# A change to a kernel

A Trainium2 kernel in Tile for eight cores. Each change is traced through the code before it is run; then its result is given, and at the end why.

## The inputs

From the reference program:

~~~python
D_MODEL = 1024
BATCH = 1
SEQ = 512
DEPTH = 1
PLE_DIM = 256
SB_HEADS = 8
SB_HEAD_DIM = 64
SB_BLOCK = 128
RET_HEADS = 8
RET_QK_DIM = 64
RET_V_DIM = 128
RET_CHUNK = 128
ROPE_BASE = 10000.0
D_FF = 2816
CONV_WIDTH = 3
EPS = 1e-6
SB_W = SB_HEADS * SB_HEAD_DIM
RET_QK_W = RET_HEADS * RET_QK_DIM
RET_V_W = RET_HEADS * RET_V_DIM
IN_SPLITS = (SB_W, SB_W, SB_W, RET_QK_W, RET_QK_W, RET_V_W, RET_V_W, D_MODEL, D_MODEL)
D_IN = SB_W * 3 + RET_QK_W * 2 + RET_V_W * 2 + D_MODEL * 2
kernel_name = "hybrid_stickbreak_retention_convglu_ple"
_drawn_inputs = setup_float32
def setup_float32(seed: int = 0) -> dict:
    key = jax.random.key(0)
    ks = jax.random.split(key, 20)
    def nrm(k, shape, fan_in):
        return jax.random.normal(k, shape, jnp.float32) * (fan_in ** -0.5)
    def gain(k, shape):
        return 1.0 + 0.1 * jax.random.normal(k, shape, jnp.float32)
    L = DEPTH
    return {
        "x": jax.random.normal(ks[0], (BATCH, SEQ, D_MODEL), jnp.float32),
        "p": jax.random.normal(ks[1], (DEPTH, BATCH, SEQ, PLE_DIM), jnp.float32),
        "g_mix": gain(ks[2], (L, D_MODEL)),
        "w_in": nrm(ks[3], (L, D_MODEL, D_IN), D_MODEL),
        "sb_q_gain": gain(ks[4], (L, SB_HEADS, SB_HEAD_DIM)),
        "sb_k_gain": gain(ks[5], (L, SB_HEADS, SB_HEAD_DIM)),
        "ret_norm_gain": gain(ks[6], (L, RET_HEADS, RET_V_DIM)),
        "w_branch_sb": nrm(ks[7], (L, SB_W, D_MODEL), SB_W),
        "w_branch_ret": nrm(ks[8], (L, RET_V_W, D_MODEL), RET_V_W),
        "w_out": nrm(ks[9], (L, D_MODEL, D_MODEL), D_MODEL),
        "g_ffn": gain(ks[10], (L, D_MODEL)),
        "w_up": nrm(ks[11], (L, D_MODEL, 2 * D_FF), D_MODEL),
        "conv_w": nrm(ks[12], (L, CONV_WIDTH, D_FF), CONV_WIDTH),
        "conv_b": 0.02 * jax.random.normal(ks[13], (L, D_FF), jnp.float32),
        "w_down": nrm(ks[14], (L, D_FF, D_MODEL), D_FF),
        "g_ple": gain(ks[15], (L, D_MODEL)),
        "w_ple_gate": nrm(ks[16], (L, D_MODEL, D_MODEL), D_MODEL),
        "w_ple_proj": nrm(ks[17], (L, PLE_DIM, D_MODEL), PLE_DIM),
    }
def setup_float32(seed=0):
    import zlib
    import numpy as np
    out = dict(_drawn_inputs(seed))
    spreads = {}
    factors = {'sb_q_gain': 3.773, 'sb_k_gain': 3.613, 'conv_b': 6.035, 'g_ple': 3.797}
    for name, (base, spread) in spreads.items():
        noise = np.random.default_rng([zlib.crc32(name.encode()), seed]).standard_normal(out[name].shape)
        drawn = base * np.exp(spread * noise) if base else spread * noise
        out[name] = __import__('jax').numpy.asarray(drawn.astype(out[name].dtype))
    for name, factor in factors.items():
        out[name] = (out[name] * factor).astype(out[name].dtype)
    return out
def setup_inputs():
    return {k: jnp.asarray(v).astype(jnp.bfloat16) for k, v in setup_float32(0).items()}
~~~

## The kernel

This version passes the check below.

~~~python
import contextlib
import numpy as np
import ml_dtypes
from concourse import mybir
import concourse.bass as bass
from concourse.libnrt import PhysicalAddress, get_dma_mask_from_physical, logical_to_physical_core_id
G = [list(range(8))]
AF = mybir.ActivationFunctionType
OP = mybir.AluOpType
BF = mybir.dt.bfloat16
F32 = mybir.dt.float32
I32 = mybir.dt.int32
EPS = 1e-6
def input_shard_spec():
    return {}
def _rot():
    half = 32
    inv = 10000.0 ** (-np.arange(half) * 2.0 / 64)
    t = np.arange(512)
    ang = (t[None, :].astype(np.float32) * inv[:, None].astype(np.float32)).astype(np.float64)
    cos, sin = np.cos(ang), np.sin(ang)
    tab = np.zeros((8, 128, 2, 512))
    for h in range(8):
        lg = np.log1p(-np.exp2(-5.0 - h))
        gq = np.exp((t - 256.0) * lg)
        gk = np.exp(-(t - 256.0) * lg) * 0.125
        for o, g in ((0, gq), (64, gk)):
            tab[h, o:o + 32, 0] = cos * g
            tab[h, o + 32:o + 64, 0] = cos * g
            tab[h, o:o + 32, 1] = sin * g
            tab[h, o + 32:o + 64, 1] = -sin * g
    return tab.reshape(8 * 128, 1024).astype(ml_dtypes.bfloat16)
def kernel(tc, ins, outs):
    nc = tc.nc
    out = outs[0]
    pid = nc.partition_id()
    r_dram = nc.inline_tensor(_rot(), name="k_rot")
    x = ins["x"][0]
    wi = ins["w_in"][0].rearrange("(k p) c -> p k c", p=128)
    ds = bass.ds
    ENG = mybir.EngineType
    with tc.sbuf_pool(name="sb", bufs=1) as P, tc.sbuf_pool(name="wk", bufs=1) as W, tc.psum_pool(
        name="ps", bufs=1
    ) as PS, tc.manual_schedule(engines={ENG.PE, ENG.Activation, ENG.DVE, ENG.Pool, ENG.SP}):
        def psum(n, bank, shape=(128, 512), dt=F32):
            return PS.tile(list(shape), dt, name=n, tag=f"bank{bank}")
        def after(dma, inst):
            tc.add_manual_dep(
                dma.ins, inst.ins.name,
                mybir.DependencyInfo(mybir.DependencyClass.Sync, mybir.DependencyReason.DATA),
                reason="load order",
            )
        r_gt = P.tile([128, 8, 2, 64], BF, name="r_gt")
        r_yr = P.tile([128, 8, 64], BF, name="r_yr")
        r_ys = P.tile([128, 9, 64], BF, name="r_ys")
        NP = 4
        r_h = [P.tile([128, 8, 2, 64], BF, name=f"r_h{a}") for a in range(NP)]
        r_rs = P.tile([128, 8, 64], F32, name="r_rs")
        r_d = [P.tile([128, 8, n_, 32], BF, name=f"r_d{i}") for i, n_ in enumerate((4, 4, 4, 4))]
        r_o = P.tile([128, 2, 8, 256], BF, name="r_o")
        shared = [r_gt, r_yr, r_ys, *r_h, r_rs, *r_d, r_o]
        with contextlib.ExitStack() as stack:
            nsem = [0]
            def send(o, s, wait=None, **kw):
                i = nsem[0]
                cc = ccs[0]
                inc = cc.remote_dma_broadcast_einops(o, s, remote_sem=cc.sems[i], **kw)
                if wait is not None:
                    cc.wait_inc(cc.sems[i], inc, acquire=[wait])
                    nsem[0] += 1
                return inc
            gmr = P.tile([8, 128], BF, name="gmr")
            vec = P.tile([18, 128], BF, name="vec")
            cvb = P.tile([4, 352], BF, name="cvb")
            nc.scalar.preload_act_table_set("natural_log_exp_and_others")
            nc.scalar.dma_start(out=gmr[:], in_=ins["g_mix"][0].rearrange("(a b) -> a b", b=128))
            xt = P.tile([128, 4, 1024], BF, name="xt", tag="xt")
            for i in range(4):
                nc.sync.dma_start(out=xt[:, i, :], in_=x[i * 128:(i + 1) * 128, :])
            wqk = P.tile([128, 8, 128], BF, name="wqk")
            nc.sync.dma_start(out=wqk[:, :, 0:64], in_=wi[:, :, ds(pid * 64, 64)])
            nc.sync.dma_start(out=wqk[:, :, 64:128], in_=wi[:, :, ds(pid * 64 + 512, 64)])
            wqr = P.tile([128, 8, 128], BF, name="wqr")
            nc.sync.dma_start(out=wqr[:, :, 0:64], in_=wi[:, :, ds(pid * 64 + 1536, 64)])
            nc.sync.dma_start(out=wqr[:, :, 64:128], in_=wi[:, :, ds(pid * 64 + 2048, 64)])
            wv = P.tile([128, 8, 192], BF, name="wv")
            nc.sync.dma_start(out=wv[:, :, 64:192], in_=wi[:, :, ds(pid * 128 + 2560, 128)])
            nc.sync.dma_start(out=wv[:, :, 0:64], in_=wi[:, :, ds(pid * 64 + 1024, 64)])
            rot = P.tile([128, 2, 512], BF, name="rot")
            nc.sync.dma_start(out=rot[:].rearrange("p a b -> p (a b)"), in_=r_dram[ds(pid * 128, 128), :])
            wg = P.tile([128, 8, 128], BF, name="wg")
            nc.sync.dma_start(out=wg[:], in_=wi[:, :, ds(pid * 128 + 3584, 128)])
            xm = P.tile([64, 1024], BF, name="xm")
            nc.sync.dma_start(out=xm[:], in_=x[ds(pid * 64, 64), :])
            pm = P.tile([64, 256], BF, name="pm")
            nc.sync.dma_start(out=pm[:], in_=ins["p"][0, 0][ds(pid * 64, 64), :])
            wgt = P.tile([128, 8, 256], BF, name="wgt")
            nc.sync.dma_start(out=wgt[:], in_=wi[:, :, ds(pid * 256 + 4608, 256)])
            wbr = P.tile([128, 8, 1024], BF, name="wbr", tag="wbr")
            br = ins["w_branch_ret"][0].rearrange("(k p) c -> p k c", p=128)
            for i in range(4):
                nc.sync.dma_start(out=wbr[:, i * 2:i * 2 + 2, :], in_=br[:, i * 2:i * 2 + 2, :])
            wbs = P.tile([128, 4, 1024], BF, name="wbs", tag="wbs")
            bs = ins["w_branch_sb"][0].rearrange("(k p) c -> p k c", p=128)
            for i in range(2):
                nc.sync.dma_start(out=wbs[:, i * 2:i * 2 + 2, :], in_=bs[:, i * 2:i * 2 + 2, :])
            wo = P.tile([128, 8, 1024], BF, name="wo")
            wo_d = ins["w_out"][0].rearrange("(k p) c -> p k c", p=128)
            def oload(i):
                return nc.sync.dma_start(out=wo[:, :, i * 256:i * 256 + 256], in_=wo_d[:, :, i * 256:i * 256 + 256])
            for i in range(3):
                oload(i)
            zt = P.tile([128, 512], BF, name="zt")
            nc.vector.memset(zt[:], 0.0)
            eps = P.tile([128, 1], F32, name="eps")
            nc.vector.memset(eps[:], EPS)
            mhalf = P.tile([128, 1], F32, name="mhalf")
            nc.vector.memset(mhalf[:], -0.5)
            mhalf = P.tile([128, 1], F32, name="mhalf")
            nc.vector.memset(mhalf[:], -0.5)
            ident = P.tile([128, 128], BF, name="ident")
            def select(t, val, op, fill, sg=1):
                nc.gpsimd.memset(t[:], val)
                nc.gpsimd.affine_select(
                    out=t[:], in_=t[:], compare_op=op, fill=fill, base=0, pattern=[[-sg, 128]], channel_multiplier=sg,
                )
            def const(n):
                return P.tile([128, 128], BF, name=n)
            select(ident, 1.0, OP.is_equal, 0.0)
            nc.gpsimd.dma_start(out=vec[16:17, 0:64], in_=ins["sb_q_gain"][0][ds(pid, 1), :])
            nc.gpsimd.dma_start(out=vec[16:17, 64:128], in_=ins["sb_k_gain"][0][ds(pid, 1), :])
            nc.gpsimd.dma_start(out=vec[17:18, :], in_=ins["ret_norm_gain"][0][ds(pid, 1), :])
            nc.gpsimd.dma_start(out=vec[0:8, :], in_=ins["g_ffn"][0].rearrange("(a b) -> a b", b=128))
            nc.gpsimd.dma_start(out=vec[8:16, :], in_=ins["g_ple"][0].rearrange("(a b) -> a b", b=128))
            c_blk, c_mneg, c_tri, c_nid, c_cm, c_perm = [const("c" + n) for n in ("blk", "mneg", "tri", "nid", "cm", "perm")]
            c_none, c_o128, c_o1024 = [const("c" + n) for n in ("none", "o128", "o1024")]
            nc.vector.memset(c_blk[:], 0.0)
            nc.vector.memset(c_blk[0:64, 0:64], 1.0 / 64)
            nc.vector.memset(c_blk[64:128, 64:128], 1.0 / 64)
            nc.vector.memset(c_none[:], -1.0)
            nc.vector.memset(c_o128[:], 1.0 / 128)
            nc.vector.memset(c_o1024[:], 1.0 / 1024)
            nc.vector.memset(c_perm[:], 0.0)
            select(c_mneg, 0.0, OP.is_gt, -30000.0, -1)
            select(c_tri, -1.0, OP.is_gt, 0.0)
            select(c_nid, -1.0, OP.is_equal, 0.0)
            select(c_cm, 1.0, OP.is_ge, 0.0, -1)
            for r_, c_ in ((32, 0), (0, 32), (96, 64), (64, 96)):
                nc.gpsimd.tensor_copy(c_perm[r_:r_ + 32, c_:c_ + 32], ident[r_:r_ + 32, r_:r_ + 32])
            nc.gpsimd.dma_start(out=cvb[0:3, :], in_=ins["conv_w"][0][:, ds(pid * 352, 352)])
            nc.gpsimd.dma_start(out=cvb[3:4, :], in_=ins["conv_b"][:, ds(pid * 352, 352)])
            abt = []
            for b in range(3):
                ab = W.tile([128, 514], BF, name="ab", bufs=3)
                nc.gpsimd.memset(ab[:, 0:2], 0.0)
                abt.append(ab)
            nc.gpsimd.memset(r_o[:], 0.0)
            cc = stack.enter_context(
                tc.collective(replica_groups=G, shared_outs=[t[:] for t in shared], sems=15)
            )
            ccs = [cc]
            wm = psum("wm", 0)
            for _ in range(5):
                nc.tensor.matmul(wm[:], lhsT=zt[:, 0:128], rhs=zt[:], start=True, stop=True)
            hT = P.tile([128, 8, 512], BF, name="hT", tag="hT")
            vp = psum("vp", 1, (128, 64), BF)
            nc.tensor.transpose(vp[:, 0:8], gmr[:], ident[0:8, 0:8])
            gm = P.tile([128, 8], F32, name="gm")
            nc.vector.tensor_copy(gm[:], vp[:, 0:8])
            ss4 = P.tile([128, 4], F32, name="ss4")
            def sumsq(i):
                junk = W.tile([128, 1024], BF, name="junk", bufs=2)
                nc.scalar.activation(junk[:], xt[:, i, :], AF.Square, accum_out=ss4[:, i:i + 1])
            def tr(i, hf):
                tp = psum("tp", (2 + i * 2 + hf) % 8, (128, 512), BF)
                for k in range(4):
                    kk = hf * 4 + k
                    nc.tensor.transpose(tp[:, k * 128:k * 128 + 128], xt[:, i, kk * 128:kk * 128 + 128], ident[:])
                if i >= 2 and hf == 1:
                    for k in range(4):
                        nc.scalar.mul(hT[:, 4 + k, i * 128:i * 128 + 128], tp[:, k * 128:k * 128 + 128], gm[:, 4 + k:5 + k])
                else:
                    nc.vector.tensor_tensor(
                        out=hT[:, hf * 4:hf * 4 + 4, i * 128:i * 128 + 128],
                        in0=tp[:].rearrange("p (k t) -> p k t", k=4),
                        in1=gm[:, hf * 4:hf * 4 + 4].unsqueeze(2).to_broadcast([128, 4, 128]),
                        op=OP.mult,
                    )
            sumsq(0)
            tr(0, 0)
            tr(0, 1)
            sumsq(1)
            for i in range(1, 4):
                tr(i, 0)
                tr(i, 1)
            sumsq(2)
            junk = W.tile([128, 1024], BF, name="junk", bufs=2)
            nc.vector.tensor_tensor_reduce(
                out=junk[:], in0=xt[:, 3, :], in1=xt[:, 3, :], scale=1.0, scalar=0.0,
                op0=OP.mult, op1=OP.add, accum_out=ss4[:, 3:4],
            )
            def projk(t, w, lo, hi, ks):
                for k in ks:
                    nc.tensor.matmul(t[0:hi - lo, :], lhsT=w[:, k, lo:hi], rhs=hT[:, k, :], start=(k == 0), stop=(k == 7))
            def projh(t, w, hf):
                for k in range(8):
                    nc.tensor.matmul(t[:, hf * 256:hf * 256 + 256], lhsT=w[:, k, :], rhs=hT[:, k, hf * 256:hf * 256 + 256], start=(k == 0), stop=(k == 7))
            p_qk = psum("p_qk", 2)
            projh(p_qk, wqk, 0)
            projh(p_qk, wqk, 1)
            ln4 = P.tile([128, 4], F32, name="ln4")
            r4 = P.tile([128, 4], F32, name="r4")
            nc.scalar.activation(ln4[:], ss4[:], AF.Ln, bias=eps[:], scale=1.0 / 1024)
            nc.scalar.activation(r4[:], ln4[:], AF.Exp, scale=-0.5)
            e4 = P.tile([128, 4], BF, name="e4")
            nc.vector.tensor_scalar(out=e4[:], in0=ss4[:], scalar1=EPS / 1024, scalar2=EPS * EPS, op0=OP.mult, op1=OP.add)
            rhi = P.tile([128, 4], BF, name="rhi")
            nc.vector.tensor_copy(rhi[:], r4[:])
            sq = W.tile([128, 512], BF, name="sq")
            nc.scalar.activation(sq[:], p_qk[:], AF.Square)
            p_qr = psum("p_qr", 4)
            projh(p_qr, wqr, 0)
            rbp = psum("rbp", 3)
            for i in range(4):
                nc.tensor.matmul(rbp[:, i * 128:i * 128 + 128], lhsT=rhi[:, i:i + 1].to_broadcast([128, 128]), rhs=ident[:], start=True, stop=True)
            rb = P.tile([128, 512], F32, name="rb")
            nc.vector.tensor_copy(rb[:], rbp[:])
            msq = psum("msq", 6)
            nc.tensor.matmul(msq[:], lhsT=c_blk[:], rhs=sq[:], start=True, stop=False)
            for i in range(4):
                nc.tensor.matmul(msq[:, i * 128:i * 128 + 128], lhsT=e4[:, i:i + 1].to_broadcast([128, 128]), rhs=ident[:], start=False, stop=(i == 3))
            lnq = W.tile([128, 512], F32, name="lnq", tag="ln")
            nc.scalar.activation(lnq[:], msq[:], AF.Ln)
            rsq = W.tile([128, 512], F32, name="rsq", tag="rs")
            nc.scalar.activation(rsq[:], lnq[:], AF.Exp, scale=-0.5)
            nc.scalar.preload_act_table_set("softplus")
            projh(p_qr, wqr, 1)
            pq = W.tile([128, 512], BF, name="pq")
            t1 = W.tile([128, 512], BF, name="t1")
            t2 = W.tile([128, 512], BF, name="t2")
            nc.vector.tensor_tensor(out=pq[:], in0=p_qr[:], in1=rb[:], op=OP.mult)
            nc.vector.tensor_tensor(out=t1[:], in0=pq[:], in1=rot[:, 0, :], op=OP.mult)
            nc.vector.tensor_tensor(out=t2[:], in0=pq[:], in1=rot[:, 1, :], op=OP.mult)
            vv = P.tile([128, 4, 192], BF, name="vv")
            pvs = [psum("pv", 7), None]
            def vproj(t):
                for k in range(8):
                    nc.tensor.matmul(
                        pvs[t // 2][:, (t % 2) * 192:(t % 2) * 192 + 192], lhsT=hT[:, k, t * 128:t * 128 + 128], rhs=wv[:, k, :],
                        start=(k == 0), stop=(k == 7),
                    )
            def vevac(i2):
                nc.vector.tensor_tensor(
                    out=vv[:, i2 * 2:i2 * 2 + 2, :], in0=pvs[i2][:, 0:384].rearrange("p (a b) -> p a b", a=2),
                    in1=r4[:, i2 * 2:i2 * 2 + 2].unsqueeze(2).to_broadcast([128, 2, 192]), op=OP.mult,
                )
            vproj(0)
            vproj(1)
            vp2 = psum("vp2", 5, (128, 64), BF)
            nc.tensor.transpose(vp2[:, 0:18], vec[:], ident[0:18, 0:18])
            vt = P.tile([128, 18], F32, name="vt")
            nc.vector.tensor_copy(vt[:], vp2[:, 0:18])
            g_ffn, g_ple = vt[:, 0:8], vt[:, 8:16]
            qkg = P.tile([128, 2], F32, name="qkg")
            nc.vector.tensor_scalar(out=qkg[0:64, 0:1], in0=vt[0:64, 16:17], scalar1=0.125, scalar2=None, op0=OP.mult)
            nc.vector.tensor_copy(qkg[64:128, 0:1], vt[64:128, 16:17])
            pr = psum("pr", 3)
            nc.tensor.matmul(pr[:], lhsT=ident[:], rhs=t1[:], start=True, stop=False)
            nc.tensor.matmul(pr[:], lhsT=c_perm[:], rhs=t2[:], start=False, stop=True)
            pvs[1] = psum("pv", 4)
            vproj(2)
            vproj(3)
            rq = P.tile([64, 512], BF, name="rq")
            rk = P.tile([64, 512], BF, name="rk")
            nc.vector.tensor_copy(rk[:], pr[64:128, :])
            nc.scalar.copy(rq[:], pr[0:64, :])
            vevac(0)
            qn = P.tile([64, 512], BF, name="qn")
            kn = P.tile([64, 512], BF, name="kn")
            for h in (slice(256, 512), slice(0, 256)):
                nc.vector.scalar_tensor_tensor(out=kn[:, h], in0=p_qk[64:128, h], scalar=qkg[64:128, 0:1], in1=rsq[64:128, h], op0=OP.mult, op1=OP.mult)
                nc.vector.scalar_tensor_tensor(out=qn[:, h], in0=p_qk[0:64, h], scalar=qkg[0:64, 0:1], in1=rsq[0:64, h], op0=OP.mult, op1=OP.mult)
            S = P.tile([128, 4, 512], BF, name="S")
            sps = []
            for j in range(4):
                n = 512 - 128 * j
                sp_ = psum("s", (5, 6, 7, 3)[j])
                sps.append(sp_)
                nc.tensor.matmul(sp_[:, 0:n], lhsT=rk[:, j * 128:j * 128 + 128], rhs=rq[:, 128 * j:], start=True, stop=True)
                if n > 128:
                    nc.scalar.copy(S[:, j, 128 * j + 128:], sp_[:, 128:n])
            vevac(1)
            for j in range(4):
                nc.vector.tensor_tensor(out=S[:, j, 128 * j:128 * j + 128], in0=sps[j][:, 0:128], in1=c_cm[:], op=OP.mult)
            segs = [(0, 0, 512), (1, 0, 384), (2, 0, 256), (3, 256, 384)]
            z23, z1, z0 = psum("z23", 0), psum("z1", 1), psum("z0", 2)
            zb = [z0, z1, z23, z23]
            def zmm(j):
                _, a, b = segs[j]
                nc.tensor.matmul(zb[j][:, a:b], lhsT=kn[:, j * 128:j * 128 + 128], rhs=qn[:, 128 * j:], start=True, stop=False)
                nc.tensor.matmul(zb[j][:, a:a + 128], lhsT=ident[:], rhs=c_mneg[:], start=False, stop=True)
            for j in (3, 2, 1, 0):
                zmm(j)
            yr = psum("yr", 4)
            for j in range(4):
                nc.tensor.matmul(yr[:, 128 * j:], lhsT=vv[:, j, 64:192], rhs=S[:, j, 128 * j:], start=(j == 0), stop=(j == 3))
            spt = [P.tile([128, 512], BF, name="sp0"), P.tile([128, 384], BF, name="sp1"), P.tile([128, 384], BF, name="sp2")]
            snt = [P.tile([128, 512], BF, name="sn0"), P.tile([128, 384], BF, name="sn1"), P.tile([128, 384], BF, name="sn2")]
            sof = lambda tl, j, a, b: (tl[2][:, 256 + a:256 + b] if j == 3 else tl[j][:, a:b])
            for j in (2, 1, 0):
                n = (512, 384, 384)[j]
                nc.scalar.activation(spt[j][:], zb[j][:, 0:n], AF.Softplus)
                nc.scalar.activation(snt[j][:], zb[j][:, 0:n], AF.Softplus, scale=-1.0)
            nc.scalar.preload_act_table_set("exp_and_others")
            yrs = W.tile([128, 512], F32, name="yrs")
            nc.vector.tensor_copy(yrs[:], yr[:])
            sqr = W.tile([128, 512], BF, name="sqr", tag="sq")
            nc.vector.tensor_tensor(out=sqr[:], in0=yrs[:], in1=yr[:], op=OP.mult)
            p_g = psum("p_g", 5)
            projk(p_g, wg, 0, 128, range(5))
            msr = psum("msr", 6)
            nc.tensor.matmul(msr[:], lhsT=c_o128[:], rhs=sqr[:], start=True, stop=True)
            projk(p_g, wg, 0, 128, range(5, 8))
            mse = W.tile([128, 512], F32, name="mse", tag="ln")
            nc.vector.tensor_scalar(out=mse[:], in0=msr[:], scalar1=EPS, scalar2=None, op0=OP.add)
            rsr = W.tile([128, 512], F32, name="rsr", tag="rs")
            nc.gpsimd.tensor_tensor(out=rsr[:], in0=mse[:], in1=mhalf[:].to_broadcast([128, 512]), op=OP.pow)
            rg5 = P.tile([128, 1], F32, name="rg5")
            nc.vector.tensor_scalar(out=rg5[:], in0=vt[:, 17:18], scalar1=0.5, scalar2=None, op0=OP.mult)
            g05 = P.tile([128, 8], F32, name="g05")
            nc.vector.tensor_scalar(out=g05[:], in0=g_ffn, scalar1=0.5, scalar2=None, op0=OP.mult)
            gr = W.tile([128, 512], BF, name="gr")
            nc.vector.tensor_tensor(out=gr[:], in0=p_g[:], in1=rb[:], op=OP.mult)
            A = P.tile([128, 4, 512], BF, name="A")
            wps = {}
            def wmm(j):
                n = 512 - 128 * j
                w_ = wps[j] = psum("w", (6, 0, 2, 1)[j])
                nc.tensor.matmul(w_[:, 0:n], lhsT=c_nid[:], rhs=sof(snt, j, 0, n), start=True, stop=False)
                nc.tensor.matmul(w_[:, 0:n], lhsT=c_tri[:], rhs=sof(spt, j, 0, n), start=False, stop=(j == 3))
                for j2 in range(j + 1, 4):
                    o = 128 * (j2 - j)
                    nc.tensor.matmul(w_[:, o:n], lhsT=c_none[:], rhs=sof(spt, j2, 0, n - o), start=False, stop=(j2 == 3))
            def aexp(j):
                nc.scalar.activation(A[:, j, 128 * j:], wps[j][:, 0:512 - 128 * j], AF.Exp)
            for j in (3, 2, 1, 0):
                wmm(j)
            aexp(3)
            aexp(2)
            thg = W.tile([128, 512], BF, name="thg", tag="pq")
            nc.scalar.activation(thg[:], gr[:], AF.Tanh, scale=0.5)
            aexp(1)
            aexp(0)
            yn = W.tile([128, 512], BF, name="yn", tag="t2")
            gsl = W.tile([128, 512], BF, name="gsl", tag="t1")
            nc.vector.scalar_tensor_tensor(out=yn[:], in0=yrs[:], scalar=rg5[:], in1=rsr[:], op0=OP.mult, op1=OP.mult)
            nc.vector.scalar_tensor_tensor(out=gsl[:], in0=thg[:], scalar=1.0, in1=gr[:], op0=OP.add, op1=OP.mult)
            s_yr = P.tile([128, 8, 64], BF, name="s_yr")
            nc.vector.tensor_tensor(out=s_yr[:].rearrange("p a b -> p (a b)"), in0=yn[:], in1=gsl[:], op=OP.mult)
            send(r_yr[:], s_yr[:], r_yr[:], rearrange="R p S f -> S p R f")
            s_gt = P.tile([128, 2, 8, 64], BF, name="s_gt")
            for b in range(2):
                pg = psum("pgt", (7, 3)[b])
                projk(pg, wgt, b * 128, b * 128 + 128, range(8))
                gts = W.tile([128, 512], BF, name="gts", bufs=2)
                nc.vector.tensor_tensor(out=gts[:], in0=pg[:], in1=rb[:], op=OP.mult)
                last_g = nc.scalar.activation(s_gt[:, b, :, :].rearrange("p a b -> p (a b)"), gts[:], AF.Tanh, scale=0.5)
                n_gt = send(r_gt[:, :, b, :], s_gt[:, b], rearrange="R p S f -> S p R f")
            cc.wait_inc(cc.sems[nsem[0]], 2 * n_gt, acquire=[r_gt[:]])
            nsem[0] += 1
            ysb = psum("ysb", 1)
            for j in range(4):
                nc.tensor.matmul(ysb[0:64, 128 * j:], lhsT=vv[:, j, 0:64], rhs=A[:, j, 128 * j:], start=(j == 0), stop=(j == 3))
            s_ys = P.tile([64, 8, 64], BF, name="s_ys")
            nc.vector.tensor_copy(s_ys[:].rearrange("p a b -> p (a b)"), ysb[0:64, :])
            n1 = send(r_ys[0:64, 1:9, :], s_ys[:], rearrange="R p S f -> S p R f")
            n2 = send(r_ys[64:128, 0:8, :], s_ys[:], rearrange="R p S f -> S p R f")
            cc.wait_inc(cc.sems[nsem[0]], n1 + n2, acquire=[r_ys[:]])
            nsem[0] += 1
            pxm = psum("pxm", 7, (128, 8, 64), BF)
            for k in range(8):
                nc.tensor.transpose(pxm[:, k, :], xm[:, k * 128:k * 128 + 128], ident[0:64, 0:64])
            after(oload(3), last_g)
            xTm = P.tile([128, 8, 64], F32, name="xTm")
            xTg = P.tile([128, 8, 64], F32, name="xTg")
            nc.vector.tensor_copy(xTm[:], pxm[:])
            nc.gpsimd.tensor_tensor(out=xTg[:], in0=xTm[:], in1=g_ffn.unsqueeze(2).to_broadcast([128, 8, 64]), op=OP.mult)
            wup_d = ins["w_up"][0].rearrange("(k p) c -> p k c", p=128)
            wa = P.tile([128, 8, 352], BF, name="wa")
            wu = P.tile([128, 8, 352], BF, name="wu")
            def wload(w_, off, i):
                return nc.sync.dma_start(out=w_[:, i * 4:i * 4 + 4, :], in_=wup_d[:, i * 4:i * 4 + 4, ds(pid * 352 + off, 352)])
            wload(wa, 0, 0)
            wload(wa, 0, 1)
            gtv = r_gt[:].rearrange("p r b f -> p (r b) f")
            mr = W.tile([128, 8, 64], BF, name="mr", tag="ln")
            msb = W.tile([128, 8, 64], BF, name="msb", tag="rs")
            mg = W.tile([128, 8, 64], BF, name="mg")
            def branch(t, w_, src, n_k, c0, gw):
                for c in range(gw):
                    cc_ = c0 + c
                    for k in range(n_k):
                        nc.tensor.matmul(t[:, c, :], lhsT=w_[:, k, cc_ * 128:cc_ * 128 + 128], rhs=src(k), start=(k == 0), stop=(k == n_k - 1))
            for g_ in range(2):
                pb = psum("pbr", (2, 3)[g_], (128, 4, 64))
                branch(pb, wbr, lambda k: r_yr[:, k, :], 8, g_ * 4, 4)
                h = slice(g_ * 4, g_ * 4 + 4)
                nc.vector.scalar_tensor_tensor(out=mr[:, h], in0=gtv[:, 8 + g_ * 4:12 + g_ * 4, :], scalar=1.0, in1=pb[:], op0=OP.add, op1=OP.mult)
            pbs = []
            for i in range(4):
                pbs.append(psum("pbs", (7, 5, 6, 3)[i], (128, 2, 64)))
                branch(pbs[i], wbs, lambda k: r_ys[:, 2 * k + 1, :], 4, i * 2, 2)
            def m1(i):
                h = slice(i * 2, i * 2 + 2)
                nc.vector.scalar_tensor_tensor(out=msb[:, h], in0=gtv[:, h], scalar=1.0, in1=pbs[i][:], op0=OP.add, op1=OP.mult)
            def m2(a, b):
                h = slice(a * 2, b * 2)
                nc.vector.tensor_tensor(out=mg[:, h], in0=msb[:, h], in1=mr[:, h], op=OP.add)
            m1(0)
            m1(1)
            m2(0, 2)
            m1(2)
            m2(2, 3)
            m1(3)
            m2(3, 4)
            s_h = P.tile([128, 8, 64], BF, name="s_h")
            x2T = P.tile([128, 8, 64], F32, name="x2T")
            sq2 = W.tile([128, 8, 64], BF, name="sq2")
            nc.scalar.preload_act_table_set("natural_log_exp_and_others")
            for q in range(4):
                po = psum("po", (4, 0, 1, 2)[q], (128, 2, 64))
                h = slice(q * 2, q * 2 + 2)
                for c in range(2):
                    cc_ = q * 2 + c
                    for k in range(8):
                        nc.tensor.matmul(po[:, c, :], lhsT=wo[:, k, cc_ * 128:cc_ * 128 + 128], rhs=mg[:, k, :], start=(k == 0), stop=(k == 7))
                for c in range(2):
                    cc_ = q * 2 + c
                    nc.vector.scalar_tensor_tensor(out=s_h[:, cc_, :], in0=po[:, c, :], scalar=g05[:, cc_:cc_ + 1], in1=xTg[:, cc_, :], op0=OP.mult, op1=OP.add)
                send(r_h[q][:], s_h[:, h, :], r_h[q][:], repeat="R p c f -> S p R c f")
                l_x2 = nc.vector.scalar_tensor_tensor(out=x2T[:, h], in0=po[:], scalar=0.5, in1=xTm[:, h], op0=OP.mult, op1=OP.add)
                nc.scalar.activation(sq2[:, h], x2T[:, h], AF.Square)
            after(wload(wu, 2816, 0), l_x2)
            pcv = psum("pcv", 3, (128, 12), BF)
            for i, (lo, hi) in enumerate(((0, 128), (128, 256), (256, 352))):
                nc.tensor.transpose(pcv[0:hi - lo, i * 4:i * 4 + 4], cvb[:, lo:hi], ident[0:4, 0:4])
            ppt = psum("ppt", 6, (128, 2, 64), BF)
            for k in range(2):
                nc.tensor.transpose(ppt[:, k, :], pm[:, k * 128:k * 128 + 128], ident[0:64, 0:64])
            cvt = P.tile([128, 12], F32, name="cvt")
            nc.vector.tensor_copy(cvt[:, 0:8], pcv[:, 0:8])
            nc.vector.tensor_copy(cvt[0:96, 8:12], pcv[0:96, 8:12])
            pT = P.tile([128, 2, 64], BF, name="pT")
            nc.vector.tensor_copy(pT[:], ppt[:])
            blks = [(0, 128), (128, 256), (256, 352)]
            pu = {}
            def bank(nm):
                if nm not in pu:
                    n = 256 if nm == "y" else 512
                    pu[nm] = psum(f"up_{nm}", {"a0": 3, "a1": 7, "x": 5, "u0": 4, "u1": 0, "y": 1}[nm], (128, n // 64, 64))
                return pu[nm]
            def up(nm, ps_):
                t, w, (lo, hi) = bank(nm), wa if nm[0] == "a" else wu, blks[int(nm[1])]
                for k in ks_of(ps_):
                    nc.tensor.matmul(t[:], lhsT=w[:, k, lo:hi], rhs=r_h[k // 2][:, :, k % 2, :], start=(k == 0), stop=(k == 7))
            def ks_of(ps_):
                return [2 * q + i for q in ps_ for i in range(2)]
            def up_x(ps_):
                t = bank("x")
                for k in ks_of(ps_):
                    for i in range(4):
                        w = wa[:, k, 256 + i * 32:288 + i * 32] if i < 3 else wu[:, k, 320:352]
                        nc.tensor.matmul(t[i * 32:i * 32 + 32], lhsT=w, rhs=r_h[k // 2][:, :, k % 2, :], start=(k == 0), stop=(k == 7))
            def up_y():
                t = bank("y")
                for k in range(8):
                    for i in range(2):
                        nc.tensor.matmul(t[i * 64:i * 64 + 64], lhsT=wu[:, k, 256:320], rhs=r_h[k // 2][:, i * 4:i * 4 + 4, k % 2, :], start=(k == 0), stop=(k == 7))
            up("a0", [0])
            up("a1", [0])
            pm2 = psum("pm2", 6)
            for k in range(8):
                nc.tensor.matmul(pm2[:, 0:64], lhsT=c_o1024[:], rhs=sq2[:, k, :], start=(k == 0), stop=(k == 7))
            ln2 = W.tile([128, 64], F32, name="ln2")
            nc.scalar.activation(ln2[:], pm2[:, 0:64], AF.Ln, bias=eps[:])
            s_rs = P.tile([128, 64], F32, name="s_rs")
            l_rs = nc.scalar.activation(s_rs[:], ln2[:], AF.Exp, scale=-0.5)
            send(r_rs[:], s_rs[:], r_rs[:], repeat="R p f -> S p R f")
            after(wload(wu, 2816, 1), l_rs)
            nc.scalar.preload_act_table_set("gelu_apprx_tanh_and_others")
            up("a0", [1, 2, 3])
            up("a1", [1, 2, 3])
            rsv = r_rs[:].rearrange("p a b -> p (a b)")
            wd = P.tile([128, 3, 1024], BF, name="wd")
            wpp = P.tile([128, 2, 1024], BF, name="wpp", tag="xt")
            wpg = P.tile([128, 8, 1024], BF, name="wpg", tag="wbr")
            act = [P.tile([128, 512], BF, name=f"act{b}") for b in range(3)]
            c0s = [W.tile([128, 512], F32, name="c0", bufs=3) for _ in range(3)]
            def rows(b):
                return blks[b][1] - blks[b][0]
            def wcol(b, j):
                return cvt[0:rows(b), b * 4 + j:b * 4 + j + 1]
            def flat(t):
                return t.rearrange("p a b -> p (a b)")
            def conv(b):
                n, src = rows(b), pu[("a0", "a1", "x")[b]]
                first = nc.vector.tensor_tensor(out=abt[b][0:n, 2:], in0=flat(src[0:n]), in1=rsv[0:n], op=OP.mult)
                nc.scalar.mul(c0s[b][0:n], abt[b][0:n, 2:514], wcol(b, 2))
                return first
            def tap(eng, b, j):
                n = rows(b)
                eng.scalar_tensor_tensor(out=c0s[b][0:n], in0=abt[b][0:n, j:j + 512], scalar=wcol(b, j), in1=c0s[b][0:n], op0=OP.mult, op1=OP.add)
            def tap_pool(b, j):
                n = rows(b)
                p1 = W.tile([128, 512], F32, name="p1", bufs=2)
                nc.gpsimd.tensor_scalar(out=p1[0:n], in0=abt[b][0:n, j:j + 512], scalar1=wcol(b, j), scalar2=None, op0=OP.mult)
                nc.gpsimd.tensor_tensor(out=c0s[b][0:n], in0=c0s[b][0:n], in1=p1[0:n], op=OP.add)
            def gelu(b):
                n = rows(b)
                nc.scalar.activation(c0s[b][0:n], c0s[b][0:n], AF.Gelu_apprx_tanh, bias=wcol(b, 3))
            def gate(out_, ge, u):
                nc.vector.tensor_tensor(out=out_, in0=ge, in1=flat(u), op=OP.mult)
            l_ab = conv(0)
            after(nc.sync.dma_start(
                out=wd[:, 0:2, :],
                in_=ins["w_down"][0][ds(pid * 352, 256), :].rearrange("(k p) c -> p k c", p=128),
            ), l_ab)
            nc.sync.dma_start(out=wd[0:96, 2, :], in_=ins["w_down"][0][ds(pid * 352 + 256, 96), :])
            nc.sync.dma_start(out=wpp[:], in_=ins["w_ple_proj"][0].rearrange("(k p) c -> p k c", p=128))
            wpg_d = ins["w_ple_gate"][0].rearrange("(k p) c -> p k c", p=128)
            for i in range(4):
                nc.sync.dma_start(out=wpg[:, i * 2:i * 2 + 2, :], in_=wpg_d[:, i * 2:i * 2 + 2, :])
            up_x(range(4))
            conv(1)
            tap(nc.vector, 0, 1)
            tap(nc.vector, 0, 0)
            gelu(0)
            up("u0", range(4))
            conv(2)
            tap_pool(2, 1)
            tap(nc.vector, 1, 1)
            tap(nc.vector, 1, 0)
            gelu(1)
            up("u1", range(4))
            gate(act[0][:], c0s[0][:], pu["u0"][:])
            tap(nc.vector, 2, 0)
            gelu(2)
            up_y()
            gate(act[1][:], c0s[1][:], pu["u1"][:])
            gate(act[2][64:96], c0s[2][64:96], pu["x"][96:128])
            for i in range(2):
                gate(act[2][0:64, i * 256:i * 256 + 256], c0s[2][0:64, i * 256:i * 256 + 256], pu["y"][i * 64:i * 64 + 64])
            pps = P.tile([128, 2, 256], BF, name="pps")
            gp32 = P.tile([128, 8], F32, name="gp32")
            nc.vector.tensor_scalar(out=gp32[:], in0=g_ple, scalar1=1.0 / 32, scalar2=None, op0=OP.mult)
            x3T = P.tile([128, 2, 8, 32], F32, name="x3T")
            x3g = P.tile([128, 2, 8, 32], BF, name="x3g")
            x3h = P.tile([128, 2, 8, 32], BF, name="x3h")
            sq3 = P.tile([128, 2, 8, 32], BF, name="sq3")
            sda = P.tile([128, 2, 8, 8, 32], BF, name="sda", tag="hT")
            th = P.tile([128, 2, 256], BF, name="th")
            xp = P.tile([128, 2, 256], F32, name="xp")
            qd = P.tile([128, 2, 256], BF, name="qd")
            s_o = P.tile([128, 2, 256], BF, name="s_o")
            pds = {}
            def down(hf, c, ks):
                if (hf, c) not in pds:
                    pds[hf, c] = psum("pd", (3, 7, 6, 2, 4, 5, 1, 0)[c], (128, 256))
                for b in ks:
                    n = blks[b][1] - blks[b][0]
                    nc.tensor.matmul(
                        pds[hf, c][:], lhsT=wd[0:n, b, c * 128:c * 128 + 128],
                        rhs=act[b][0:n].rearrange("p (s f) -> p s f", s=8)[:, :, hf * 32:hf * 32 + 32],
                        start=(b == 0), stop=(b == 2),
                    )
            def evac(hf, c):
                nc.vector.tensor_tensor(
                    out=sda[:, hf, :, c, :], in0=pds[hf, c][:].rearrange("p (s f) -> p s f", s=8),
                    in1=r_rs[:, :, hf * 32:hf * 32 + 32], op=OP.mult,
                )
            def exchange(i, hf, c0, c1):
                inc = send(r_d[i][:], sda[:, hf, :, c0:c1, :], None if i < 2 else r_d[i][:], rearrange="R p S c f -> S p R c f")
                if i == 1:
                    cc.wait_inc(cc.sems[nsem[0]], 2 * inc, acquire=[r_d[0][:], r_d[1][:]])
                    nsem[0] += 1
            def qt(t, cq):
                return t[cq * 32:cq * 32 + 32]
            def gather(i, hf, c0, c1, bank, between=lambda: None):
                ps_ = psum("psum_q", bank)
                n = (c1 - c0) * 32
                for r in range(8):
                    nc.tensor.matmul(ps_[:, 0:n], lhsT=ident[:], rhs=r_d[i][:, r, :, :].rearrange("p c f -> p (c f)"), start=(r == 0), stop=(r == 7))
                s = (slice(None), hf, slice(c0, c1))
                nc.vector.tensor_tensor(out=x3T[s], in0=ps_[:, 0:n].rearrange("p (c f) -> p c f", f=32), in1=x2T[:, c0:c1, hf * 32:hf * 32 + 32], op=OP.add)
                between()
                nc.vector.tensor_tensor(out=x3g[s], in0=x3T[s], in1=gp32[:, c0:c1].unsqueeze(2).to_broadcast([128, c1 - c0, 32]), op=OP.mult)
                nc.scalar.activation(sq3[s], x3T[s], AF.Square)
            def low(hf, c0, c1):
                s = (slice(None), hf, slice(c0, c1))
                nc.scalar.copy(x3h[s], x3T[s])
            pg = [None, None]
            pms, pt = [None, None], [None, None]
            def msum(hf):
                pms[hf] = psum("pms", (1, 0)[hf], (128, 1))
                for cq in range(4):
                    for k in range(8):
                        nc.tensor.matmul(qt(pms[hf], cq), lhsT=sq3[:, hf, k, :], rhs=c_o1024[:, 0:1], start=(k == 0), stop=(k == 7))
            def ple(hf, ks):
                if pg[hf] is None:
                    pg[hf] = psum("pg", (4, 5)[hf], (128, 256))
                for k in ks:
                    for cq in range(4):
                        nc.tensor.matmul(qt(pg[hf], cq), lhsT=x3g[:, hf, k, :], rhs=wpg[:, k, cq * 256:cq * 256 + 256], start=(k == 0), stop=(k == 7))
            def tok(hf):
                pt[hf] = psum("pt", (3, 7)[hf], (128, 256))
                for o in range(2):
                    for cq in range(4):
                        oo = qt(pt[hf], cq)[:, o * 128:o * 128 + 128]
                        nc.tensor.matmul(oo, lhsT=x3h[:, hf, cq * 2 + o, :], rhs=ident[:], start=True, stop=True)
            rn = [None, None]
            def rnorm(hf):
                ms = W.tile([128, 1], F32, name="ms", bufs=2)
                nc.vector.tensor_scalar(out=ms[:], in0=pms[hf][:], scalar1=EPS, scalar2=1.0 / 256, op0=OP.add, op1=OP.mult)
                rn[hf] = W.tile([128, 1], F32, name="rn", bufs=2)
                nc.gpsimd.tensor_tensor(out=rn[hf][:], in0=ms[:], in1=mhalf[:], op=OP.pow)
            def tanh(hf):
                nc.scalar.activation(th[:, hf], pg[hf][:], AF.Tanh, scale=rn[hf][:, 0:1])
            def xpart(hf):
                nc.vector.tensor_tensor(out=xp[:, hf], in0=pps[:, hf], in1=pt[hf][:], op=OP.add)
            def gated(hf):
                nc.vector.tensor_tensor(out=qd[:, hf], in0=th[:, hf], in1=pps[:, hf], op=OP.mult)
            def final(hf):
                nc.vector.tensor_tensor(out=s_o[:, hf], in0=qd[:, hf], in1=xp[:, hf], op=OP.add)
            for b in (0, 1):
                for c in range(4):
                    down(0, c, [b])
            ppp = psum("ppp", 0)
            for hf in range(2):
                for k in range(2):
                    for cq in range(4):
                        nc.tensor.matmul(
                            qt(ppp, cq)[:, hf * 256:hf * 256 + 256], lhsT=pT[:, k, hf * 32:hf * 32 + 32],
                            rhs=wpp[:, k, cq * 256:cq * 256 + 256], start=(k == 0), stop=(k == 1),
                        )
            nc.scalar.mul(pps[:].rearrange("p a b -> p (a b)"), ppp[:], 0.5)
            for hf in range(2):
                for c in range(8):
                    down(hf, c, [2] if hf == 0 and c < 4 else [0, 1, 2])
                    evac(hf, c)
                    if c % 4 == 3:
                        exchange(hf * 2 + c // 4, hf, c - 3, c + 1)
            so_sem = [cc.sems[nsem[0] + i] for i in range(4)]
            def collect(pieces):
                for arm in tc.SwitchCoreId([ENG.Pool]):
                    rank = arm.logical % 8
                    phys = [logical_to_physical_core_id(arm.logical - rank + r, arm.node_id_4, trn_type="TRN2") for r in range(8)]
                    to = PhysicalAddress.from_phys(phys[0], node_id=arm.node_id_4)
                    masks = [get_dma_mask_from_physical(p_, phys[0]) for p_ in phys]
                    for i, hf, a, b in pieces:
                        cc.remote_dma(
                            r_o[a:b, hf, rank], s_o[a:b, hf], remote_sem=so_sem[i],
                            pid=to.pnc, routing_id=to.rid, dma_engine_mask=masks[rank],
                        )
                    if rank == 0:
                        for i, hf, a, b in pieces:
                            cc.wait_inc(so_sem[i], sum(bin(m).count("1") for m in masks), acquire=[r_o[a:b, hf]])
            gather(0, 0, 0, 4, 3)
            low(0, 0, 4)
            gather(1, 0, 4, 8, 7)
            low(0, 4, 8)
            gather(2, 1, 0, 4, 6)
            low(1, 0, 4)
            ple(0, range(4))
            msum(0)
            rnorm(0)
            gather(3, 1, 4, 8, 2)
            ple(0, range(4, 8))
            tanh(0)
            low(1, 4, 8)
            tok(0)
            xpart(0)
            gated(0)
            ple(1, range(4))
            msum(1)
            rnorm(1)
            final(0)
            collect([(0, 0, 0, 64), (1, 0, 64, 128)])
            ple(1, range(4, 8))
            tok(1)
            xpart(1)
            tanh(1)
            gated(1)
            final(1)
            collect([(2, 1, 0, 64), (3, 1, 64, 128)])
            ov = out[0].rearrange("(r h t) (q f) -> h q t r f", r=8, h=2, q=4)
            for arm in tc.SwitchCoreId([ENG.SP, ENG.Activation]):
                if arm.logical % 8 == 0:
                    for hf in range(2):
                        for cq in range(4):
                            (nc.sync, nc.scalar)[cq % 2].dma_start(out=ov[hf, cq], in_=r_o[cq * 32:cq * 32 + 32, hf])
~~~

## The check

Each version is built for the chip and then run in the instruction-level simulator with its race detector on. The run must end, and the outputs must be finite and agree with the reference within bounds. A version can fail by a data race, a semaphore race, a deadlock, NaN or inf, wrong values, a read of memory that it has not written, or a refusal by the build. The simulator fills memory that was never written with NaN and refuses most reads of bytes that still belong to an earlier tile. Tile gives a tile its slot at its first write; tiles of one tag take their slots in the order in which the code first writes them, while other ready work may be reordered; a deadlock over slots is found when the kernel is built.

## Change 1, to the kernel above

~~~diff
--- before.py
+++ after.py
@@ -311,20 +311,18 @@
                 n = (512, 384, 384)[j]
                 nc.scalar.activation(spt[j][:], zb[j][:, 0:n], AF.Softplus)
                 nc.scalar.activation(snt[j][:], zb[j][:, 0:n], AF.Softplus, scale=-1.0)
-            nc.scalar.preload_act_table_set("exp_and_others")
-            yrs = W.tile([128, 512], F32, name="yrs")
-            nc.vector.tensor_copy(yrs[:], yr[:])
+            nc.scalar.preload_act_table_set("natural_log_exp_and_others")
             sqr = W.tile([128, 512], BF, name="sqr", tag="sq")
-            nc.vector.tensor_tensor(out=sqr[:], in0=yrs[:], in1=yr[:], op=OP.mult)
+            nc.vector.tensor_tensor(out=sqr[:], in0=yr[:], in1=yr[:], op=OP.mult)
             p_g = psum("p_g", 5)
             projk(p_g, wg, 0, 128, range(5))
             msr = psum("msr", 6)
             nc.tensor.matmul(msr[:], lhsT=c_o128[:], rhs=sqr[:], start=True, stop=True)
             projk(p_g, wg, 0, 128, range(5, 8))
-            mse = W.tile([128, 512], F32, name="mse", tag="ln")
-            nc.vector.tensor_scalar(out=mse[:], in0=msr[:], scalar1=EPS, scalar2=None, op0=OP.add)
+            lnr = W.tile([128, 512], F32, name="lnr", tag="ln")
+            nc.scalar.activation(lnr[:], msr[:], AF.Ln, bias=eps[:])
             rsr = W.tile([128, 512], F32, name="rsr", tag="rs")
-            nc.gpsimd.tensor_tensor(out=rsr[:], in0=mse[:], in1=mhalf[:].to_broadcast([128, 512]), op=OP.pow)
+            nc.scalar.activation(rsr[:], lnr[:], AF.Exp, scale=-0.5)
             rg5 = P.tile([128, 1], F32, name="rg5")
             nc.vector.tensor_scalar(out=rg5[:], in0=vt[:, 17:18], scalar1=0.5, scalar2=None, op0=OP.mult)
             g05 = P.tile([128, 8], F32, name="g05")
@@ -345,15 +343,14 @@
                 nc.scalar.activation(A[:, j, 128 * j:], wps[j][:, 0:512 - 128 * j], AF.Exp)
             for j in (3, 2, 1, 0):
                 wmm(j)
-            aexp(3)
-            aexp(2)
+            for j in (3, 2, 1, 0):
+                aexp(j)
+            nc.scalar.preload_act_table_set("exp_and_others")
             thg = W.tile([128, 512], BF, name="thg", tag="pq")
             nc.scalar.activation(thg[:], gr[:], AF.Tanh, scale=0.5)
-            aexp(1)
-            aexp(0)
             yn = W.tile([128, 512], BF, name="yn", tag="t2")
             gsl = W.tile([128, 512], BF, name="gsl", tag="t1")
-            nc.vector.scalar_tensor_tensor(out=yn[:], in0=yrs[:], scalar=rg5[:], in1=rsr[:], op0=OP.mult, op1=OP.mult)
+            nc.vector.scalar_tensor_tensor(out=yn[:], in0=yr[:], scalar=rg5[:], in1=rsr[:], op0=OP.mult, op1=OP.mult)
             nc.vector.scalar_tensor_tensor(out=gsl[:], in0=thg[:], scalar=1.0, in1=gr[:], op0=OP.add, op1=OP.mult)
             s_yr = P.tile([128, 8, 64], BF, name="s_yr")
             nc.vector.tensor_tensor(out=s_yr[:].rearrange("p a b -> p (a b)"), in0=yn[:], in1=gsl[:], op=OP.mult)
~~~

### Trace

1. The hunks, in the diff's order.
 - The table preload after the softplus loop changes from "exp_and_others" to "natural_log_exp_and_others".
 - `yrs` (SBUF, pool W, its own tag) and its `tensor_copy` from bank 4 go.
 - `sqr` (tag "sq") is now `in0=yr[:], in1=yr[:]`, both bank 4.
 - `mse` (tag "ln", DVE) becomes `lnr` (tag "ln", ACT), reading bank 6 with `bias=eps[:]`.
 - `rsr` (tag "rs") moves from a Pool `pow` to an ACT `Exp` with scale -0.5.
 - The four `aexp` calls become one loop ahead of a new `preload_act_table_set("exp_and_others")`, and `thg` follows it.
 - `yn` takes `in0=yr[:]` instead of `yrs[:]`.
 - No semaphore, collective or DMA line changes.

2. Table sets. After the change ACT runs softplus for j=2,1,0, then the natural-log set, then `Ln` on `msr`, `Exp` into `rsr`, four `Exp` into `A`, then the exp set, then `Tanh` for `thg` and for `s_gt`. The Trainium skill's ScalarE page says that the natural-log set holds both exp and ln, and that `exp_and_others` includes tanh. So each function runs with a set that has it. The next preload before the `Square` and `Ln` of the second norm is still printed, `nc.scalar.preload_act_table_set("natural_log_exp_and_others")` before the `po` loop. Closed.

3. Is `rsr` the same number by the new route? The old value is (msr + EPS)^(-0.5). The new one is exp(-0.5 * ln(msr + eps)), with `eps` a [128,1] F32 tile set by `nc.vector.memset(eps[:], EPS)` near the top and already read by `ln4`. For msr = 1, ln gives about 1e-6 and exp gives about 1. With a correct `msr` it is always above 0, so there is no NaN. Closed on the formula; it depends on `msr` being right, which step 7 takes up.

4. Can the queues wait on each other? The schedule is manual for all five engines, so each keeps the written order.
 - PE: four `yr` matmuls, `p_g` k=0..4, `msr` (needs `sqr`), `p_g` k=5..7, `wmm(3)`, `wmm(2)`, `wmm(1)`, `wmm(0)`.
 - DVE: `sqr`, `rg5`, `g05`, `gr` (needs `p_g`), `yn` (needs `rsr`), `gsl` (needs `thg`), `s_yr`.
 - ACT: softplus, `lnr` (needs `msr`), `rsr`, `aexp(3)`, `aexp(2)`, `aexp(1)`, `aexp(0)`, `thg` (needs `gr`).

 First trip, j=3: `wmm(3)` takes bank 6, held by `msr`; its last reader is now `lnr` on ACT. `lnr` needs only `msr`, which stands before `wmm(3)` on PE. No cycle. Middle trip, j=2: bank 0, held by `z23`, whose readers are the softplus calls, earlier on ACT. j=1: bank 2, `z0`, likewise. Last trip, j=0: bank 1, `z1`, likewise. `thg` needs `gr`, and `gr` stands before `yn` on DVE. No instruction waits on a later one in its own queue. Closed.

5. Does `yr` now live too long in bank 4? Before, `sqr` read it last; now `yn` does. The next tile with tag `bank4` is `po` for q=0, first written after the branch matmuls. Those read `r_yr`, acquired through a send of `s_yr`, which comes from `yn`. So bank 4 is free by data dependence alone. Between `yr` and `po` nothing takes bank 4: `p_g` is 5, `msr` 6, the `w` tiles 6, 0, 2, 1, `pgt` 7 and 3, `ysb` 1, `pxm` 7, `pbr` 2 and 3, `pbs` 7, 5, 6, 3. Closed.

6. SBUF slots and leftover names. Tag "ln": `lnq` was read by `rsq`'s `Exp`, earlier on ACT; `lnr` follows, then `mr`. Tag "rs": `rsq` was last read by the `qn` and `kn` instructions on DVE; those feed `zmm`, which precedes softplus, so ACT can write `rsr`. Removing `yrs` frees 2 KiB per partition. Every `yrs` use printed is gone: the copy, `sqr` and `yn`. `mhalf` still has a reader in `rnorm`. Tag "pq" for `thg`: `pq`'s readers `t1` and `t2` finished long before. Closed by the printed lines.

7. Operand places. `lnr` reads PSUM and SBUF pointers on ACT, which is allowed. `yn` is `in0=yr[:]` in PSUM, `scalar=rg5[:]` in SBUF and `in1=rsr[:]` in SBUF: one PSUM tensor input, in range. The question is `nc.vector.tensor_tensor(out=sqr[:], in0=yr[:], in1=yr[:], op=OP.mult)`. `yr = psum("yr", 4)` is a PSUM tile of [128,512] F32, so both tensor inputs are PSUM. The PSUM page of the Trainium skill states that a VectorE instruction may take at most one tensor input from PSUM, and that with two the second is read as zeros without an error. It lists as exceptions pointer scalars and two match pairs; two views of the same tile are not among them. The removed line `nc.vector.tensor_copy(yrs[:], yr[:])` was what kept one input in SBUF.

8. What follows from step 7. If a builder check holds that rule, the instruction is refused before anything runs. If the simulator instead follows the chip, `sqr` is 0 everywhere, `msr` is 0, `rsr` = (1e-6)^(-0.5) = 1000 at all 512 columns, and `yn` is 1000 * rg5 * yr instead of the normalised value. That is finite, and the retention branch is scaled far off. If neither models it, the square is right and the rest is sound. No printed line shows which check is made, so that much is open.

9. Weighing. Queues, banks, slots, table sets and the formula close. The one fault is the two-PSUM operand pair of `sqr`, met on every schedule. A refusal of an operand pair that the hardware rules exclude comes before any run, so it ranks first; wrong values through `rsr` = 1000 come second. A pass remains possible only where neither the build nor the simulator holds the rule. The forecast is a refusal at the build.

Verdict before the run: the build refuses it (chance of passing: 24 in 100).

### Result

The version was refused by the build.

~~~text
AssertionError: tensor_tensor: in0 and in1 cannot both be in PSUM; an instruction reads at most one non-scalar input from PSUM (copy one to SBUF first)
~~~

## Trying a fix

Steps 7 and 8 found this. The message's `in0` and `in1` are the two `yr[:]` operands of `sqr`, both in bank 4, where one PSUM input is the limit. A repair must square `yr` through one tensor input; ACT `Square` does so without bringing `yrs` back.

~~~diff
--- before.py
+++ after.py
@@ -314,5 +314,5 @@
             nc.scalar.preload_act_table_set("natural_log_exp_and_others")
             sqr = W.tile([128, 512], BF, name="sqr", tag="sq")
-            nc.vector.tensor_tensor(out=sqr[:], in0=yr[:], in1=yr[:], op=OP.mult)
+            nc.scalar.activation(sqr[:], yr[:], AF.Square)
             p_g = psum("p_g", 5)
             projk(p_g, wg, 0, 128, range(5))
~~~

One PSUM input remains, and `yn` has `kn`'s form. `Square` already runs under the natural-log set for `sq` and `sq2`. The new risk is queue order: `sqr` now follows softplus on ACT, but softplus needs only `z` tiles, written before `yr` on PE, and `msr` comes after both. Tag `sq` was last read by `msq`, long before. Bank 4 stays held until `yn`, well before `po`. A second hidden fault looks unlikely. Chance of passing: 90 in 100.

The patched version passed the check.

The run confirms that the build accepts the operands and that outputs stay in bounds; the patched version was not run on a chip. The patch cures the fault, because `Square` takes `yr` as its only tensor input, and no part of the change is undone. It gives up an overlap: `sqr` left the DVE queue and now follows softplus on ACT, so `msr` and the last three `p_g` matmuls wait behind softplus too. Squaring through one tensor input was not the only possible repair: `tensor_tensor` may keep its two inputs if one of them is a copy in SBUF, as the message says.

## Why change 1 failed

A VectorE instruction may take at most one tensor input from PSUM, and a tile named twice counts as two. The Trainium skill's PSUM page gives the limit, and the builder's refusal shows that it holds for one tile named twice. In the passing kernel `nc.vector.tensor_copy(yrs[:], yr[:])` protected the square by putting one operand in SBUF; the change deleted that copy.

The trace in hindsight. Step 7 decided it. Step 4 is false in its banks: "First trip, j=3: `wmm(3)` takes bank 6", then "j=2: bank 0", "j=1: bank 2" and "j=0: bank 1". By `(6, 0, 2, 1)[j]`, j=3 takes bank 1 (`z1`), j=2 bank 2 (`z0`), j=1 bank 0 (`z23`) and j=0 bank 6 (`msr`). Its finding survives, since softplus and `lnr` precede the `aexp` calls on ACT and neither waits for `wmm`; in the patched version the same holds for `sqr` on ACT. Step 8 left open whether the builder checks the rule; the message settles that it does.

To carry over. When a change drops a PSUM-to-SBUF copy and feeds a VectorE instruction from the PSUM tile instead, count its PSUM tensor inputs (pointer scalars do not count), and count a tile named twice as two.
